# A change to a kernel

A Trainium2 kernel in raw Bass. Each change is traced through the code before it is run; then its result is given, and at the end why.

## The inputs

From the reference program:

~~~python
D_MODEL = 1024
BATCH = 1
SEQ = 512
DEPTH = 1
N_META = 16
HEAD_DIM = 64
SWA_Q_HEADS = D_MODEL // (2 * HEAD_DIM)
SWA_KV_HEADS = max(SWA_Q_HEADS // 4, 1)
SWA_GROUP = SWA_Q_HEADS // SWA_KV_HEADS
FOX_HEADS = D_MODEL // (2 * HEAD_DIM)
SWA_Q_W = SWA_Q_HEADS * HEAD_DIM
SWA_KV_W = SWA_KV_HEADS * HEAD_DIM
FOX_W = FOX_HEADS * HEAD_DIM
D_MIX = SWA_Q_W + FOX_W
OFF_QA = SWA_Q_W
OFF_KA = OFF_QA + SWA_KV_W
OFF_VA = OFF_KA + SWA_KV_W
OFF_QB = OFF_VA + FOX_W
OFF_KB = OFF_QB + FOX_W
OFF_VB = OFF_KB + FOX_W
D_PROJ = OFF_VB + FOX_HEADS
WINDOW = 128
BLOCK = 128
N_BUCKETS = 32
MAX_DISTANCE = 128
D_FF = -(-8 * D_MODEL // (3 * 256)) * 256
EPS = 1e-6
NEG_INF = -1e30
DEPTH_2 = 2
CONF_WIDTH = 512
CONF_KERNEL = 31
SC_WIDTH = 512
SC_KERNEL = 3
MLA_HEADS = 8
QK_NOPE = 64
QK_ROPE = 32
V_HEAD = 64
Q_LORA = 384
KV_LORA = 256
MLA_WIDTH = MLA_HEADS * V_HEAD
ROPE_THETA = 10000.0
Q_BLOCK = 128
N_BRANCH = 3
LN_EPS = 1e-5
RMS_EPS = 1e-6
ADA_SCALE = 0.5
def setup_inputs(seed=0):
    out = dict(first_inputs(seed))
    for name, value in second_inputs(seed + 1).items():
        if name != "x":
            out[name + "_2"] = value
    return out
def setup_inputs(seed=0):
    import zlib
    import numpy as np
    out = dict(_drawn_inputs(seed))
    spreads = {}
    factors = {'sinks': 8.0,
     'b_ada_2': 4.742,
     'conv_a_w_2': 3.335,
     'conv_a_b_2': 8.0,
     'ln_a_g_2': 8.0,
     'ln_a_b_2': 8.0,
     'w_a_out_2': 3.112,
     'q_norm_g_2': 8.0,
     'kv_norm_g_2': 8.0,
     'w_uq_2': 8.0,
     'w_ukv_2': 5.327,
     'w_c_out_2': 5.282}
    for name, (base, spread) in spreads.items():
        noise = np.random.default_rng([zlib.crc32(name.encode()), seed]).standard_normal(out[name].shape)
        drawn = base * np.exp(spread * noise) if base else spread * noise
        out[name] = __import__('jax').numpy.asarray(drawn.astype(out[name].dtype))
    for name, factor in factors.items():
        out[name] = (out[name] * factor).astype(out[name].dtype)
    return out
~~~

## The kernel

This version passes the check below. Parts that the changes do not touch are left out, as marked.

~~~python
import math
from contextlib import ExitStack
import numpy as np
import concourse.bass as bass
from concourse import mybir
ALU = mybir.AluOpType
ACT = mybir.ActivationFunctionType
AX = mybir.AxisListType
F32 = mybir.dt.float32
F32R = mybir.dt.float32r
I32 = mybir.dt.int32
P = 128
T = 512
NM = 16
D = 1024
KD = D // P
DH = 64
HEADS = 8
FF = 2816
KF = FF // P
NB = T // P
LAYERS = 2
CA, TAPS, CB = 512, 31, 3
KC = CA // P
BIG = 1e30
DEEPNORM_ALPHA = (2 * LAYERS) ** 0.25
MLA_SCALE = (64 + 32) ** -0.5
# ... lines 28 to 33 left out
S_IN, S_OUT, S_GU, S_DOWN = 0, 9, 13, 35
SLOTS1 = 46
# ... lines 36 to 38 left out
N_SLOTS = SLOTS1 + LAYERS * SLOTS2
ROW_W, ROW_M = 384, 272
ROW = ROW_W + ROW_M
V_BADA, V_CAW = 0, 24
V_CAB = V_CAW + KC * TAPS
V_LAG, V_LAB = V_CAB + KC, V_CAB + 2 * KC
# ... lines 45 to 51 left out
class Tally:
    def __init__(self, base=0):
        self.base, self.n = base, 0
    def add(self, k=1):
        self.n += k
    def val(self, extra=0):
        return self.base + (self.n + extra)
class Fills:
    def __init__(self, base0=0, base1=0):
        self.f = [Tally(base0), Tally(base1)]
    def take(self, b):
        self.f[b].add()
        return self.f[b].val()
class Chain:
    def __init__(self, eng, sem, base=0):
        self.eng, self.sem, self.base, self.n = eng, sem, base, 0
    def mark(self, ins):
        ins.then_inc(self.sem, 1)
        self.n += 1
        return self.n
    def need(self, mark):
# ... lines 73 to 86 stand in the diff
DENSE_STEPS = KD * (Q2_TILES + QA_TILES) + 4 * OF_TILES
FIRST_STEPS = 4
def dense_until(u):
    q2 = KD * Q2_TILES
# ... lines 91 to 99 left out
        return t, i % KD, KD, S_Q2 + t // 2, t % 2
    t = (i - n1) // 4
    return Q2_TILES + QA_TILES + t, (i - n1) % 4, 4, S_OF + t // 4, t % 4
def tiles_ended(u):
# ... lines 104 to 110 stand in the diff
        at = [base]
        def sb_at(name, shape, dt, offset):
            assert offset + 4 * int(np.prod(shape[1:])) <= nc.sbuf_usable_end // 32 * 32, name
            return nc.alloc_sbuf_tensor_at(name, shape, dt, offset=offset)
        def sb(name, shape, dt=F32, offset=None):
            if offset is not None:
                at[0] = offset
            t = sb_at(name, shape, dt, at[0])
            at[0] += (4 * int(np.prod(shape[1:])) + 31) // 32 * 32
            return t
        def sem(name):
            return ctx.enter_context(nc.semaphore(name))
        h = sb("h", [P, KD, T])
        o_xh = at[0]
        Xh = sb("Xh", [P, KD, T], F32R)
        o_xl = at[0]
        Xl = sb("Xl", [P, KD, T], F32R)
        Xf = sb_at("Xf", [P, KD, T], F32, o_xl)
# ... lines 129 to 132 left out
        ident = sb("ident", [P, P])
        ones = sb("ones", [P, P])
        mask = sb("mask", [P, NM + 384 + P])
        vec1 = sb("vec1", [P, 4 * KD])
        vec2 = sb("vec2", [P, LAYERS, NV2])
        ropec = sb("ropec", [P, 4])
        ada = sb("ada", [P, LAYERS * 24])
        eps = sb("eps", [P, 2])
        pos = sb_at("pos", [P, T], I32, at[0])
        rope_q = sb("rope_q", [P, T])
        o_sq = at[0]
        sq = sb("sq", [P, 2, T])
        acc = sb("acc", [P, T])
        R = sb("R", [P, T])
        tmp = sb("tmp", [P, 2, T])
        nmax = sb("nmax", [P, 4])
        rsum = sb("rsum", [P, 4])
# ... lines 150 to 155 stand in the diff
        Qa = sb("Qa", [P, 4, T])
        o_kb = at[0]
        Kb = sb("Kb", [P, HEADS, NM + T])
        Ka = sb("Ka", [P, NM + T])
        V = sb("V", [P, NB, 640])
        Vm = sb("Vm", [NM, 640])
        y1 = sb_at("y1", [P, KD, T], F32, o_qb)
        fox_h = [sb_at(f"fox_h{i}", [P, T], F32R, o_kb + 8 * (NM + T) * i) for i in range(4)]
        fox_l = [sb_at(f"fox_l{i}", [P, T], F32R, o_kb + 8 * (NM + T) * i + 4 * T) for i in range(4)]
        oh = [t[:, :] for t in fox_h] + [Xh[:, 4 + i, :] for i in range(4)]
        ol = [t[:, :] for t in fox_l] + [Xl[:, 4 + i, :] for i in range(4)]
# ... lines 167 to 205 left out
        act_h = sb("act_h", [P, 4, T], F32R)
        act_l = sb("act_l", [P, 4, T], F32R)
        ada_w = sb("ada_w", [P, 2, D])
        cact = sb("cact", [P, D])
        sgate = sb("sgate", [P, 2, T])
        ada_prod = sb("ada_prod", [P, D], offset=R0 + KF * 4 * T)
# ... lines 212 to 226 left out
        lat = sb("lat", [P, 5, T], offset=o_ain)
        lat_h = sb("lat_h", [P, 5, T], F32R, offset=o_pc)
        lat_l = sb("lat_l", [P, 5, T], F32R)
        krope = sb("krope", [P, 2, T])
# ... lines 231 to 247 left out
        ps = ctx.enter_context(nc.psum_tensor("ps", [P, 8 * T], F32))
        def bank(b, n=T, p0=0, p1=P, c0=0):
            return ps[p0:p1, b * T + c0:b * T + c0 + n]
        def vec(L, c):
            return vec2[:, bass.ds(L, 1), c]
        B_O, B_ST = 6, 7
# ... lines 254 to 260 left out
        w_lo_done = sem("w_lo_done")
        tile_full = sem("tile_full")
        slot_done = sem("slot_done")
        bank_read = [sem("bank_read0"), sem("bank_read1")]
# ... lines 265 to 270 stand in the diff
        lo_done = sem("lo_done")
        dve_own = sem("dve_own")
        act_own = sem("act_own")
        init_done = sem("init_done")
# ... lines 275 to 305 left out
        pt_done = sem("pt_done")
        pv_done = sem("pv_done")
        o_hi = sem("o_hi")
        o_lo = sem("o_lo")
# ... lines 310 to 316 stand in the diff
        ada_done = sem("ada_done")
        ada_copied = sem("ada_copied")
        pos_in = sem("pos_in")
        ang_done = sem("ang_done")
# ... lines 321 to 338 left out
        ln_out = sem("ln_out")
        h_scaled = sem("h_scaled")
        scratch = nc.dram_tensor("bias_scratch", (HEADS, P * ROW + ROW), F32, kind="Internal").ap()
        block = ctx.enter_context(nc.Block())
        N_CONST = 8
        @block.sync
        def _(sp):
            for i in range(4):
# ... lines 347 to 361 stand in the diff
        def _(pool):
            for dst, src in ((ident, "ident"), (mask, "mask"), (vec1, "vec1"), (vec2, "vec2"), (ropec, "ropec"),
                             (cum_tri, "cum_tri")):
                view = dst[:, :, :] if len(dst.shape) == 3 else dst[:, :]
                pool.dma_start(view, a[src]).then_inc(consts_in, 16)
            pool.dma_start(bfb[:, :], a["b_forget"].partition_broadcast(P)).then_inc(consts_in, 16)
            pool.dma_start(sinkb[:, :], a["sinks"].partition_broadcast(P)).then_inc(consts_in, 16)
            pool.dma_start(pos[:, :], a["positions"].partition_broadcast(P)).then_inc(pos_in, 16)
            def add_up(n, norm, tiles):
                if not (isinstance(norm, int) and norm == 0):
                    pool.wait_ge(consts_in, 16 * N_CONST)
                    pool.wait_ge(sum_full, norm)
                (first, s0, c0), (second, s1, c1) = tiles[:2]
                pool.wait_ge(s0, c0)
                pool.wait_ge(s1, c1)
                nc.gpsimd.tensor_tensor(acc[:, :], first, second, ALU.add).then_inc(sq_added, 2)
                for j, (src, ready, count) in enumerate(tiles[2:]):
                    pool.wait_ge(ready, count)
                    pool.wait_ge(sq_added, n + (j + 2))
                    nc.gpsimd.tensor_tensor(acc[:, :], acc[:, :], src, ALU.add).then_inc(sq_added, 1)
            def squares(k0, n, ready):
                return [(sq[:, (k0 + j) % 2, :], sq_ready, ready + (j + 1)) for j in range(n)]
            def add_squares(norm):
                add_up(KD * norm, norm, squares(0, KD, KD * norm))
# ... lines 386 to 391 left out
            def skew(dst, c0, n):
                src = scratch[:, c0:c0 + P * (ROW - 1)].rearrange("h (p r) -> p h r", r=ROW - 1)[:, :, 0:n]
                pool.dma_start(dst, src).then_inc(bias_in, 16)
            skew(bias0[:, :, 0:NM], ROW_W + P - 1 + P, NM)
            skew(bias0[:, :, NM:NM + P], P - 1 + P, P)
            skew(bias1[:, :, 0:NM], ROW_W + P - 1, NM)
            skew(bias1[:, :, NM:NM + 2 * P], P - 1, 2 * P)
            pool.wait_ge(cum_done, 2)
# ... lines 400 to 421 stand in the diff
                add_up(n, norm, squares(0, 3, nsq))
                add_up(n + 3, norm + 1, squares(1, 2, nsq + 3))
                pool.wait_ge(aug_in, 32)
                pool.wait_ge(kpe_both, L + 1)
                pool.wait_ge(sq_added, n + 5)
                pool.sem_inc(pool_step, 1)
                nc.gpsimd.tensor_copy(K[DH:P, :, :], krope[DH:P, 0:1, :].to_broadcast([DH, HEADS, T])
                                      ).then_inc(kpe_spread, 1)
                pool.wait_ge(kpe_spread, L + 1)
                add_up(n + 5, norm + 2, [(cacc[:, j, :], conv_done, KC * L + (j + 1)) for j in range(KC)])
                add_up(n + (5 + KC), norm + 3, squares(0, KC, nsq + 5))
# ... lines 433 to 437 left out
        def _(pe):
            def wait_fill(fills, b):
                v = fills.f[b].val()
                if not (isinstance(v, int) and v == 0):
                    pe.wait_ge(bank_read[b], v)
                fills.take(b)
            def mm3(o_, whi, wlo, xhi, xlo, start, stop):
                nc.tensor.matmul(o_, whi, xhi, start=start, stop=False)
                nc.tensor.matmul(o_, whi, xlo, start=False, stop=False)
                return nc.tensor.matmul(o_, wlo, xhi, start=False, stop=stop)
            def keep_busy(n, o_, cols=P):
                for _ in range(n):
                    nc.tensor.matmul(o_, ident[:, :], mask[:, 0:cols], start=True, stop=True)
            def w(g, c0, n=P):
                return w_hi[:, g % NBUF, c0:c0 + n], w_lo[:, g % NBUF, c0:c0 + n]
            def pair_tile(g, j, fills, xwait=None):
                wait_fill(fills, j)
                for k in range(KD):
                    if xwait is not None:
                        pe.wait_ge(*xwait(k))
                    whi, wlo = w(g, k * 2 * P + j * P)
                    last = mm3(bank(j), whi, wlo, Xh[:, k, :], Xl[:, k, :], k == 0, k == KD - 1)
                return last
            def meta_tile(g, j, b):
                for k in range(KD):
                    whi, wlo = w(g, k * 2 * P + j * P)
                    last = mm3(bank(b, NM), whi, wlo, Mh[:, k, :], Ml[:, k, :], k == 0, k == KD - 1)
                return last
            def pair_slot(g, fills, xwait=None):
                pe.wait_ge(w_lo_done, g + 1)
                for j in range(2):
                    last = pair_tile(g, j, fills, xwait if j == 0 else None)
                    last.then_inc(tile_full if j == 0 else slot_done, 1)
            def sums(norm, n_added):
                pe.wait_ge(sq_added, n_added)
                if not (isinstance(norm, int) and norm == 0):
                    pe.wait_ge(rt_done, norm)
                nc.tensor.matmul(bank(B_ST), ones[:, :], acc[:, :], start=True, stop=True).then_inc(sum_full, 1)
# ... lines 476 to 636 left out
            def dense(until):
                nonlocal done
                for i in range(done, until):
# ... lines 640 to 643 left out
                    if g < S_OF:
                        whi, wlo = w(g, k * 2 * P + j * P)
                        xh, xl = Xh[:, k, :], Xl[:, k, :]
                    else:
                        if tile == Q2_TILES + QA_TILES:
                            pe.wait_ge(o_lo, k + 1)
                        whi, wlo = w(g, k * T + j * P)
# ... lines 651 to 658 left out
            for b in range(2):
                pe.wait_ge(bank_read[b], fills.f[b].val())
# ... lines 661 to 670 left out
            for g in range(S_OW, S_GU):
                pe.wait_ge(w_lo_done, g + 1)
                for j in range(4):
                    wait_fill(fills, j % 2)
                    for k in range(4):
                        if g == S_OW and j == 0:
                            pe.wait_ge(o_lo, 4 + k + 1)
# ... lines 678 to 723 stand in the diff
                for s in range(2):
                    g = G + (L_UQ + s)
                    pe.wait_ge(w_lo_done, g + 1)
                    if s == 0:
                        pe.wait_ge(lo_done, split0 + (KD + 3))
                    for j in range(4):
                        wait_fill(fills, j % 2)
                        for k in range(3):
                            whi, wlo = w(g, k * 4 * P + j * P)
                            last = mm3(bank(j % 2), whi, wlo, lat_h[:, k, :], lat_l[:, k, :], k == 0, k == 2)
                        last.then_inc(slot_done if j == 3 else tile_full, 1)
                g = G + L_UKV
                pe.wait_ge(w_lo_done, g + 1)
                pe.wait_ge(lo_done, split0 + (KD + 5))
                for j in range(4):
                    wait_fill(fills, j % 2)
                    for k in range(2):
                        whi, wlo = w(g, k * 4 * P + j * P)
                        last = mm3(bank(j % 2), whi, wlo, lat_h[:, 3 + k, :], lat_l[:, 3 + k, :], k == 0, k == 1)
                    last.then_inc(tile_full, 1)
                for t in range(NB):
                    wait_fill(fills, t % 2)
                    for k in range(2):
                        whi, wlo = w(g, D + k * T, T)
# ... lines 748 to 785 left out
                def y_slot(s, yh, yl, ready):
                    pe.wait_ge(w_lo_done, G + (s + 1))
                    for j in range(4):
                        wait_fill(fills, j % 2)
                        for k in range(KC):
                            if j == 0:
                                pe.wait_ge(lo_done, split0 + (ready - KC + 1 + k))
                            whi, wlo = w(G + s, k * 4 * P + j * P)
                            last = mm3(bank(j % 2), whi, wlo, yh[:, k, :], yl[:, k, :], k == 0, k == KC - 1)
                        last.then_inc(slot_done if j == 3 else tile_full, 1)
# ... lines 796 to 801 left out
                for s in range(4):
                    pair_slot(G + (L_M + 12 + s), fills)
                    if s < 2:
                        sums(nsum + (2 + s), nadd + (5 + KC * (s + 1)))
                for s in range(2):
                    y_slot(L_M + 16 + s, ya_h, ya_l, KD + 5 + 3 * KC)
                for s in range(4):
                    pair_slot(G + (L_WO + s), fills,
                              xwait=(lambda k: (lo_done, split0 + (KD + 5 + 3 * KC + k + 1))) if s == 0 else None)
                sums(nsum + 4, nadd + (5 + 2 * KC + KD))
                sums(nsum + 5, nadd + (5 + 2 * KC + 2 * KD))
                assert fills.f[0].n == FILL2 and fills.f[1].n == FILL2, (fills.f[0].n, fills.f[1].n)
        @block.scalar
        def _(sc):
# ... lines 816 to 822 stand in the diff
                    sc.wait_ge(slot_done, g - NBUF + 1)
                c = slice(0, SLOT) if part is None else slice(part * SLOT // 4, (part + 1) * SLOT // 4)
                last = act_(w_hi[:, g % NBUF, c], w_raw[:, g % NBUF, c], ACT.Copy)
                last.then_inc(w_hi_done, 4 if part is None else 1)
            def square(src, n, k, width=D):
                if not (isinstance(n, int) and n < 2):
                    sc.wait_ge(sq_added, n - 1)
                act_(sq[:, k % 2, :], src, ACT.Square, scale=width ** -0.5).then_inc(sq_ready, 1)
            def root(norm, e=0):
                sc.wait_ge(sum_full, norm + 1)
                act_(R[:, :], bank(B_ST), ACT.Sqrt, bias=eps[:, e:e + 1]).then_inc(rt_done, 1)
            def hi(dst, n, k, src=None):
                sc.wait_ge(t_ready, n + 1)
                act_(dst, tmp[:, k % 2, :] if src is None else src, ACT.Copy).then_inc(hi_done, 1)
            def full(tf, g, last):
                if last:
                    sc.wait_ge(slot_done, g + 1)
                else:
                    tf.add()
                    sc.wait_ge(tile_full, tf.val())
# ... lines 843 to 919 left out
            def exp_unit(u):
# ... lines 921 to 923 left out
                c0 = (3 + 2 * (u % 2)) * T - (NM if not swa and b == 3 else 0)
# ... lines 925 to 943 left out
            def out_hi(i):
# ... lines 945 to 947 left out
                act_(oh[i], bank(B_O + i % 2), ACT.Copy).then_inc(o_hi, 1)
            def dense_read(t):
# ... lines 950 to 954 left out
                elif t < Q2_TILES + QA_TILES:
                    act_(Qa[:, t - Q2_TILES, :], bank(t % 2), ACT.Copy, scale=-0.125).then_inc(bank_read[t % 2], 1)
                else:
                    act_(y1[:, t - Q2_TILES - QA_TILES, :], bank(t % 2), ACT.Copy).then_inc(bank_read[t % 2], 1)
            sc.wait_ge(aug_in, 32)
            exp_unit(0)
            for u in range(UNITS):
# ... lines 962 to 965 left out
                    dense_read(t)
                if u in SPLITS:
                    slot_hi(*SPLITS[u])
# ... lines 969 to 998 stand in the diff
                    sc.wait_ge(slot_done, q + (S_DOWN - 1))
                for kk in range(2):
                    act_(act_h[:, 2 * (q % 2) + kk, :], act[:, 2 * q + kk, :], ACT.Copy).then_inc(ah_done, 1)
# ... lines 1002 to 1021 stand in the diff
                split0 = SP1 + SP2 * L
                nsum = NORM1 + NORM2 * L
                nadd = SQ1 + SQ2 * L
# ... lines 1025 to 1038 stand in the diff
                sc.wait_ge(kpe_done, L + 1)
                act_(krope[96:P, 0, :], krope[64:96, 0, :], ACT.Copy).then_inc(kpe_both, 1)
                next_hi(L_CG + 1)
                for j in range(2):
                    full(tf, G + L_CG, j == 1)
                    act_(cg[:, j, :], bank(j), ACT.Silu).then_inc(bank_read[j], 1)
                root(nsum + 1)
                for j in range(3, 5):
                    hi(lat_h[:, j, :], split0 + (KD + j), KD + j)
                next_hi(L_CG + 2)
                for j in range(2):
                    full(tf, G + (L_CG + 1), j == 1)
                    act_(cg[:, 2 + j, :], bank(j), ACT.Silu).then_inc(bank_read[j], 1)
# ... lines 1052 to 1055 left out
                for j in range(4):
                    full(tf, G + L_UKV, False)
                    for e in range(2):
                        last = act_(K[0:DH, 2 * j + e, :], bank(j % 2, T, DH * e, DH * (e + 1)), ACT.Copy,
                                    scale=-MLA_SCALE)
# ... lines 1061 to 1076 left out
                for hd in range(HEADS):
                    if hd < 6:
                        next_hi(L_A + hd + 1)
                    for b in range(NB):
                        n = P * (b + 1)
                        sc.wait_ge(max2_done, U0 + (NB * hd + b + 1))
                        act_(Pc[:, P * tri(b):P * tri(b) + n], bank(2 + b, n), ACT.Exp, scale=-1.0,
                             bias=nmax[:, b:b + 1], accum_out=rsum[:, b:b + 1]).then_inc(exp2_done, 1)
# ... lines 1085 to 1118 left out
                for s in range(4):
# ... lines 1120 to 1124 left out
                    if s == 1:
                        root(nsum + 3, 1)
                        for t in range(KC):
                            sc.wait_ge(ln_mid, (KC + KD) * L + (t + 1))
                            act_(cacc[:, t, :], cacc[:, t, :], ACT.Silu, scale=vec(L, V_LAG + t),
                                 bias=vec(L, V_LAB + t)).then_inc(ya_act, 1)
# ... lines 1131 to 1133 left out
                for s in range(2):
                    next_hi(L_M + 17 + s)
                    tf.add(3)
                    for j in range(4 * s, 4 * s + 4):
                        sc.wait_ge(t_ready, split0 + (KD + 17 + j + 1))
                        act_(Xh[:, j, :], m[:, j, :], ACT.Copy).then_inc(hi_done, 1)
# ... lines 1140 to 1146 left out
                for j in range(KD):
                    sc.wait_ge(ln_mid, (KC + KD) * L + (KC + j + 1))
                    act_(h[:, j, :], h[:, j, :], ACT.Identity, scale=vec(L, V_LG + j), bias=vec(L, V_LB + j)
                         ).then_inc(ln_out, 1)
                assert tf.n == TF2, tf.n
        @block.vector
        def _(ve):
            own = Chain(ve, dve_own)
            def tt(o_, a_, b_, op):
                return nc.vector.tensor_tensor(o_, a_, b_, op)
            def ts(o_, a_, s1, s2, op0, op1=None):
                return nc.vector.tensor_scalar(o_, a_, s1, s2, op0, op1) if op1 is not None else \
                    nc.vector.tensor_scalar(o_, a_, s1, s2, op0)
# ... lines 1160 to 1166 stand in the diff
                last = tt(w_lo[:, g % NBUF, c], w_raw[:, g % NBUF, c], w_hi[:, g % NBUF, c], ALU.subtract)
                if part in (None, 3):
                    last.then_inc(w_lo_done, 1)
            def rest(n, k, xh, xl, src=None):
                ve.wait_ge(hi_done, n + 1)
                tt(xl, tmp[:, k % 2, :] if src is None else src, xh, ALU.subtract).then_inc(lo_done, 1)
            def split(items, n0, k0):
                for i, (pre, _, _) in enumerate(items):
                    if not (isinstance(n0, int) and n0 + i < 2):
                        ve.wait_ge(lo_done, n0 + (i - 1))
                    pre(tmp[:, (k0 + i) % 2, :]).then_inc(t_ready, 1)
# ... lines 1178 to 1180 left out
            def split_input(pre, n0):
                for j in range(KD):
                    pre(Xf[:, j, :], j).then_inc(t_ready, 1)
                    if j:
                        rest(n0 + (j - 1), 0, Xh[:, j - 1, :], Xl[:, j - 1, :], src=Xf[:, j - 1, :])
                rest(n0 + (KD - 1), 0, Xh[:, KD - 1, :], Xl[:, KD - 1, :], src=Xf[:, KD - 1, :])
            def inv_root(norm):
                ve.wait_ge(rt_done, norm + 1)
                own.link(nc.vector.reciprocal(R[:, :], R[:, :]))
            def full(tf, g, last):
                if last:
                    ve.wait_ge(slot_done, g + 1)
                else:
                    tf.add()
                    ve.wait_ge(tile_full, tf.val())
# ... lines 1196 to 1276 left out
            def max_unit(u):
# ... lines 1278 to 1287 left out
                c0 = (3 + 2 * (u % 2)) * T - (NM if u < UNITS // 2 and b == 3 else 0)
# ... lines 1289 to 1291 left out
            def norm_unit(u):
# ... lines 1293 to 1299 left out
                ts(Pr[:, u % 3, 0:n], Pr[:, u % 3, 0:n], rinv[:, k:k + 1], None, ALU.mult).then_inc(p_done, 1)
            def out_lo(i):
                ve.wait_ge(o_hi, i + 1)
                tt(ol[i], bank(B_O + i % 2), oh[i], ALU.subtract).then_inc(o_lo, 1)
            max_unit(0)
            for u in range(UNITS):
# ... lines 1306 to 1309 left out
                if u + 1 < UNITS:
                    max_unit(u + 1)
                if u in SPLITS:
                    slot_lo(*SPLITS[u])
# ... lines 1314 to 1357 stand in the diff
                    r = 2 * (q % 2) + kk
# ... lines 1359 to 1379 stand in the diff
                own = Chain(ve, dve_own, OWN1 + OWN2 * L)
                tf = Tally(TF1 + TF2 * L)
                G = SLOTS1 + SLOTS2 * L
                split0 = SP1 + SP2 * L
                nsum = NORM1 + NORM2 * L
                bf = Fills(FILL1[0] + FILL2 * L, FILL1[1] + FILL2 * L)
                def next_lo(s):
# ... lines 1387 to 1400 stand in the diff
                own.link(tt(krope[64:96, 0, :], krope[64:96, 0, :], krope[64:96, 1, :], ALU.add))
                ts(krope[64:96, 0, :], krope[64:96, 0, :], -MLA_SCALE, None, ALU.mult).then_inc(kpe_done, 1)
                def latents(norm, j0, j1, g0):
                    inv_root(norm)
                    split([((lambda o_, j=j: stt(o_, lat[:, j, :], vec(L, g0 + j - j0), R[:, :], ALU.mult, ALU.mult)),
                            lat_h[:, j, :], lat_l[:, j, :]) for j in range(j0, j1)], split0 + (KD + j0), KD + j0)
                latents(nsum, 0, 3, V_QG)
                next_lo(L_CG + 1)
                latents(nsum + 1, 3, 5, V_KG)
                next_lo(L_CG + 2)
# ... lines 1411 to 1413 left out
                for s in range(2):
                    next_lo(L_UQ + s + 1)
                    for j in range(4):
                        full(tf, G + (L_UQ + s), j == 3)
                        tt(Q[:, 4 * s + j, :], bank(j % 2), rope_q[:, :], ALU.mult).then_inc(bank_read[j % 2], 1)
# ... lines 1419 to 1726 left out
~~~

## The check

Each version is built for the chip and then run in the instruction-level simulator with its race detector on. The run must end, and the outputs must be finite and agree with the reference within bounds. A version can fail by a data race, a semaphore race, a deadlock, NaN or inf, wrong values, a read of memory that it has not written, or a refusal by the build. The simulator fills memory that was never written with NaN and refuses most reads of bytes that still belong to an earlier tile. The race detector takes semaphore waits and drains, with what follows from them, as order. Queue order serves between TensorE's matmuls and transposes, except in the row-tile case below; on another engine it does not order a compute instruction's write after an earlier compute instruction's read, whatever the distance. It also counts as data races, when nothing orders them, two engines on one PSUM bank and 32-partition quadrant, reads included; two matmuls from different row tiles of one tiling mode into one bank and quadrant; and two Pool instructions in which different Q7 cores both read or both write the same 16 partitions, the cores being counted from each operand's start partition. A wait on an engine's compute instruction covers its earlier compute instructions. Most reads of SBUF or PSUM bytes last written under another tensor's name are refused, padding included.

## Change 1, to the kernel above

~~~diff
--- before.py
+++ after.py
@@ -73,14 +73,14 @@
         self.eng.wait_ge(self.sem, self.base + mark)
     def link(self, ins):
         self.need(self.mark(ins))
-TF1, TF2 = 3 + NB + 1 + 3 + 6 + 6 + KF, 66
+TF1, TF2 = 3 + NB + 1 + 3 + 6 + 6 + KF + KD - 1, 66
 FILL1 = (5 + 3 + 4 + 4 + KF + 1, 4 + 3 + 4 + 4 + KF + 1)
 FILL2 = 55
 SQ1, SQ2 = 4 * KD, 5 + 2 * KC + 2 * KD
 SQUARES2 = 5 + KC + KD
 NORM1, NORM2 = 4, 6
 SP1, SP2 = 2 * KD, KD + 5 + 3 * KC + KD
-OWN1, OWN2 = 134, 177
+OWN1, OWN2 = 164, 177
 UNITS = 2 * HEADS * NB
 S_Q2, S_QA, S_OF, S_OW = 6, 7, 9, 11
 Q2_TILES, QA_TILES, OF_TILES = 2, 4, 8
@@ -104,7 +104,7 @@
     return [dense_step(i)[0] for i in range(dense_until(u - 1), dense_until(u))
             if dense_step(i)[1] == dense_step(i)[2] - 1]
 SPLITS = {u0 + 2 * k: (g, k) for u0, g in ((1, 7), (9, 8), (18, 9), (31, 10), (44, 11), (55, 12)) for k in range(4)}
-def program(nc, a, out, block1_only=False):
+def program(nc, a, out):
     ctx = ExitStack()
     with ctx:
         base = (nc.sbuf_base + 31) // 32 * 32
@@ -150,6 +150,9 @@
         rinv = sb("rinv", [P, 4])
         esink = sb("esink", [P, 4])
         ada_sum = sb("ada_sum", [P, 2])
+        rs = sb("rs", [P, NB])
+        ri = sb("ri", [P, NB])
+        warm = sb("warm", [P, 1])
         R0 = at[0]
         o_qb = at[0]
         Qb = sb("Qb", [P, HEADS, T])
@@ -265,6 +268,9 @@
         sq_ready = sem("sq_ready")
         sq_added = sem("sq_added")
         sum_full = sem("sum_full")
+        diag_done = sem("diag_done")
+        r_spread = sem("r_spread")
+        sgate_done = sem("sgate_done")
         rt_done = sem("rt_done")
         t_ready = sem("t_ready")
         hi_done = sem("hi_done")
@@ -310,7 +316,6 @@
         ah_done = sem("ah_done")
         al_done = sem("al_done")
         down_read = sem("down_read")
-        h_done = sem("h_done")
         adaw_in = [sem("adaw_in0"), sem("adaw_in1")]
         c_in = sem("c_in")
         cact_done = sem("cact_done")
@@ -347,15 +352,11 @@
                 sp.dma_start(h[:, 2 * i:2 * i + 2, :], a["xT"][:, 2 * i:2 * i + 2, :]).then_inc(x_in[i], 16)
             def load(g):
                 sp.dma_start(w_raw[:, g % NBUF, :], a["w"][g, :, :]).then_inc(w_landed[g % NBUF], 16)
-            n_slots = SLOTS1 if block1_only else N_SLOTS
-            for g in range(n_slots):
+            for g in range(N_SLOTS):
                 if g >= NBUF:
                     sp.wait_ge(slot_done, g - NBUF + 1)
                 load(g)
-            if block1_only:
-                sp.wait_ge(h_done, 2 * KD)
-            else:
-                sp.wait_ge(ln_out, LAYERS * KD)
+            sp.wait_ge(ln_out, LAYERS * KD)
             sp.dma_start(out, h[:, :, :]).then_inc(out_done, 16)
             sp.wait_ge(out_done, 16)
         @block.gpsimd
@@ -400,22 +401,22 @@
             pool.wait_ge(rows_out, 1)
             pool.dma_start(Kb[64:65, :, :], cum[:, :]).then_inc(aug_in, 16)
             pool.dma_start(Qb[65:66, :, :], ncum[:, NM:NM + T]).then_inc(aug_in, 16)
-            if not block1_only:
-                pool.wait_ge(slot_done, S_OW + 1)
-                pool.dma_start(cact[:, :], a["c"].partition_broadcast(P)).then_inc(c_in, 16)
-                def load_ada(t):
-                    pool.dma_start(ada_w[:, t % 2, :], a["w_ada"][t, :, :]).then_inc(adaw_in[t % 2], 16)
-                for t in range(2):
-                    load_ada(t)
-            add_squares(1)
+            pool.wait_ge(slot_done, S_OW + 1)
+            pool.dma_start(cact[:, :], a["c"].partition_broadcast(P)).then_inc(c_in, 16)
+            def load_ada(t):
+                pool.dma_start(ada_w[:, t % 2, :], a["w_ada"][t, :, :]).then_inc(adaw_in[t % 2], 16)
+            for t in range(2):
+                load_ada(t)
+            def add_early_squares(norm, late):
+                add_up(KD * norm, norm, squares(0, KD - late, KD * norm))
+                pool.wait_ge(sum_full, norm + 1)
+                pool.sem_inc(sq_added, late)
+            add_early_squares(1, 1)
             add_squares(2)
-            if not block1_only:
-                for t in range(2, LAYERS * 24):
-                    pool.wait_ge(ada_done, t)
-                    load_ada(t)
-            add_squares(3)
-            if block1_only:
-                return
+            for t in range(2, LAYERS * 24):
+                pool.wait_ge(ada_done, t)
+                load_ada(t)
+            add_early_squares(3, 2)
             for L in range(LAYERS):
                 n, norm = SQ1 + SQ2 * L, NORM1 + NORM2 * L
                 nsq = SQ1 + SQUARES2 * L
@@ -678,46 +679,99 @@
                         whi, wlo = w(g, k * T + j * P)
                         last = mm3(bank(j % 2), whi, wlo, oh[4 + k], ol[4 + k], k == 0, k == 3)
                     last.then_inc(slot_done if j == 3 else tile_full, 1)
-            keep_busy(4, bank(B_O), T)
-            sums(1, 2 * KD)
-            keep_busy(10, bank(B_O), T)
+            def token_sums(norm, n_added, late, b):
+                pe.wait_ge(sq_added, n_added)
+                pe.wait_ge(rt_done, norm)
+                for t in range(NB):
+                    nc.tensor.matmul(bank(b, 1, c0=t), acc[:, t * P:(t + 1) * P], ones[:, 0:1], start=t == 0, stop=False)
+                for i in late:
+                    pe.wait_ge(sq_ready, KD * norm + i + 1)
+                    for t in range(NB):
+                        last = nc.tensor.matmul(bank(b, 1, c0=t), sq[:, i % 2, t * P:(t + 1) * P], ones[:, 0:1],
+                                                start=False, stop=i == KD - 1 and t == NB - 1)
+                last.then_inc(sum_full, 1)
+            def spread(n, b):
+                pe.wait_ge(diag_done, n)
+                for t in range(NB):
+                    last = nc.tensor.matmul(bank(b, P, c0=P * t), ones[:, :], tmp[:, 1, t * P:(t + 1) * P],
+                                            start=True, stop=True)
+                last.then_inc(r_spread, 1)
+            def two_slots(g, ready):
+                pe.wait_ge(w_lo_done, g + 2)
+                for k in range(KD):
+                    pe.wait_ge(lo_done, ready + k + 1)
+                    for i in range(4):
+                        whi, wlo = w(g + i // 2, k * 2 * P + i % 2 * P)
+                        last = mm3(bank(i), whi, wlo, Xh[:, k, :], Xl[:, k, :], k == 0, k == KD - 1)
+                        if k == KD - 1:
+                            last.then_inc(tile_full if i % 2 == 0 else slot_done, 1)
+            token_sums(1, 2 * KD - 1, (KD - 1,), B_ST)
+            keep_busy(1, bank(B_O), T)
+            spread(1, 5)
+            keep_busy(3, bank(B_O), T)
+            for b in range(2):
+                wait_fill(fills, b)
+            two_slots(S_GU, KD)
             sums(2, 3 * KD)
-            keep_busy(10, bank(B_O), T)
-            for k in range(KD):
-                pe.wait_ge(lo_done, KD + k + 1)
-            for g in range(S_GU, S_DOWN):
-                pair_slot(g, fills)
+            for b in range(2):
+                fills.f[b].add(1)
+            for g in range(S_GU + 2, S_DOWN):
+                pe.wait_ge(w_lo_done, g + 1)
+                for j in range(2):
+                    pe.wait_ge(bank_read[j], fills.f[j].val(-1))
+                    fills.take(j)
+                    for k in range(KD):
+                        whi, wlo = w(g, k * 2 * P + j * P)
+                        last = mm3(bank(2 * ((g - S_GU) % 2) + j), whi, wlo, Xh[:, k, :], Xl[:, k, :],
+                                   k == 0, k == KD - 1)
+                    last.then_inc(tile_full if j == 0 else slot_done, 1)
             for b in range(2):
                 wait_fill(fills, b)
             def down_slot(q):
                 g = S_DOWN + q
                 pe.wait_ge(w_lo_done, g + 1)
-                for kk in range(2):
-                    pe.wait_ge(al_done, 2 * q + kk + 1)
+                def product(kk, j):
                     r = 2 * (q % 2) + kk
+                    whi, wlo = w(g, kk * D + j * P)
+                    return mm3(bank(j), whi, wlo, act_h[:, r, :], act_l[:, r, :],
+                               q == 0 and kk == 0, q == KF // 2 - 1 and kk == 1)
+                if q < KF // 2 - 1:
+                    for kk in range(2):
+                        pe.wait_ge(al_done, 2 * q + kk + 1)
+                        for j in range(KD):
+                            last = product(kk, j)
+                    last.then_inc(slot_done, 1)
+                else:
+                    pe.wait_ge(al_done, 2 * q + 2)
                     for j in range(KD):
-                        whi, wlo = w(g, kk * D + j * P)
-                        last = mm3(bank(j), whi, wlo, act_h[:, r, :], act_l[:, r, :],
-                                   q == 0 and kk == 0, q == KF // 2 - 1 and kk == 1)
-                last.then_inc(slot_done, 1)
+                        product(0, j)
+                        product(1, j).then_inc(tile_full if j < KD - 1 else slot_done, 1)
             pe.wait_ge(rt_done, 3)
             for q in range(KF // 2):
                 down_slot(q)
             pe.wait_ge(down_read, KD - 2)
-            sums(3, 4 * KD)
+            token_sums(3, 4 * KD - 2, (KD - 2, KD - 1), 4)
+            keep_busy(1, bank(B_O), T)
+            spread(2, 5)
+            keep_busy(3, bank(B_O), T)
             assert (fills.f[0].n, fills.f[1].n) == FILL1, (fills.f[0].n, fills.f[1].n)
-            if block1_only:
-                return
             for L in range(LAYERS):
                 fills = Fills(FILL1[0] + FILL2 * L, FILL1[1] + FILL2 * L)
                 G = SLOTS1 + SLOTS2 * L
                 nsum = NORM1 + NORM2 * L
                 nadd = SQ1 + SQ2 * L
                 split0 = SP1 + SP2 * L
-                for s in range(3):
-                    pair_slot(G + s, fills, xwait=(lambda k: (lo_done, split0 + (k + 1))) if s == 0 else None)
-                    if s == 1:
-                        sums(nsum, nadd + 3)
+                for b in range(2):
+                    wait_fill(fills, b)
+                two_slots(G, split0)
+                sums(nsum, nadd + 3)
+                pe.wait_ge(w_lo_done, G + 3)
+                for j in range(2):
+                    fills.f[j].add(2)
+                    for k in range(KD):
+                        whi, wlo = w(G + 2, k * 2 * P + j * P)
+                        last = mm3(bank(4 + j), whi, wlo, Xh[:, k, :], Xl[:, k, :], k == 0, k == KD - 1)
+                    last.then_inc(tile_full if j == 0 else slot_done, 1)
                 pair_slot(G + L_CG, fills)
                 sums(nsum + 1, nadd + 5)
                 pair_slot(G + (L_CG + 1), fills)
@@ -816,7 +870,7 @@
             def act_(o_, i_, f, **kw):
                 return nc.scalar.activation(o_, i_, f, **kw)
             def slot_hi(g, part=None):
-                if g >= (SLOTS1 if block1_only else N_SLOTS):
+                if g >= N_SLOTS:
                     return
                 sc.wait_ge(w_landed[g % NBUF], 16 * (g // NBUF + 1))
                 if g >= NBUF:
@@ -969,30 +1023,37 @@
                 if u % (2 * NB) == 1 and u > 1:
                     out_hi(u // (2 * NB) - 1)
             out_hi(7)
+            def token_root(norm, b):
+                sc.wait_ge(sum_full, norm + 1)
+                act_(rs[:, :], bank(b, NB), ACT.Sqrt, bias=eps[:, 0:1]).then_inc(rt_done, 1)
+            act_(warm[:, :], eps[:, 0:1], ACT.Sqrt)
             for s in range(S_OW, S_GU):
-                if s == S_OW:
-                    slot_hi(S_GU)
                 for j in range(4):
                     full(tf, s, j == 3)
                     n = 4 * (s - S_OW) + j
                     sc.wait_ge(bank_read[j % 2], FILL1[j % 2] - KF - 4 + n // 2)
                     square(y1[:, n, :], KD + n, n)
-            root(1)
+                    if n == 2:
+                        slot_hi(S_GU)
+                    if n == KD - 2:
+                        slot_hi(S_GU + 1)
+            token_root(1, B_ST)
             for j in range(KD):
-                sc.wait_ge(h_done, j + 1)
+                sc.wait_ge(t_ready, KD + j + 1)
+                act_(Xh[:, j, :], h[:, j, :], ACT.Identity, scale=vec1[:, 2 * KD + j:2 * KD + j + 1]
+                     ).then_inc(hi_done, 1)
                 square(h[:, j, :], 2 * KD + j, j)
+            slot_hi(S_GU + 2)
             root(2)
-            for j in range(KD):
-                hi(Xh[:, j, :], KD + j, j, Xf[:, j, :])
-            if not block1_only:
-                sc.wait_ge(c_in, 16)
-                act_(cact[:, :], cact[:, :], ACT.Silu).then_inc(cact_done, 1)
+            sc.wait_ge(c_in, 16)
+            act_(cact[:, :], cact[:, :], ACT.Silu).then_inc(cact_done, 1)
             f0, f1 = FILL1[0] - KF, FILL1[1] - KF
             for t in range(KF):
-                slot_hi(S_GU + t + 1)
-                sc.wait_ge(tile_full, tf.val(1 + t))
+                if t:
+                    slot_hi(S_GU + t + 2)
+                sc.wait_ge(bank_read[0], f0 + t)
                 sc.wait_ge(bank_read[1], f1 - 2 + t)
-                act_(sgate[:, t % 2, :], bank(0), ACT.Silu).then_inc(bank_read[0], 1)
+                act_(sgate[:, t % 2, :], tmp[:, t % 2, :], ACT.Silu).then_inc(sgate_done, 1)
             tf.add(KF)
             def down_hi(q):
                 if q >= 2:
@@ -1002,20 +1063,16 @@
             sc.wait_ge(bank_read[1], FILL1[1] - 1)
             for q in range(KF // 2):
                 if q:
-                    slot_hi(S_DOWN + q)
+                    slot_hi(S_DOWN + q + 1)
                 down_hi(q)
-            if not block1_only:
-                slot_hi(SLOTS1)
-            sc.wait_ge(slot_done, SLOTS1)
-            if not block1_only:
-                sc.wait_ge(ada_done, 2 * KF + 1)
+            act_(warm[:, :], eps[:, 0:1], ACT.Sqrt)
             for j in range(KD):
+                full(tf, SLOTS1 - 1, j == KD - 1)
                 square(bank(j), 3 * KD + j, j)
-                act_(y[:, j, :], bank(j), ACT.Copy).then_inc(bank_read[j] if j < 2 else down_read, 1)
-            root(3)
+                if j == KD - 2:
+                    slot_hi(SLOTS1 + 1)
+            token_root(3, 4)
             assert tf.n == TF1, tf.n
-            if block1_only:
-                return
             for L in range(LAYERS):
                 G = SLOTS1 + SLOTS2 * L
                 tf = Tally(TF1 + TF2 * L)
@@ -1025,14 +1082,17 @@
                 b1 = FILL1[1] + FILL2 * L
                 def next_hi(s):
                     slot_hi(G + s)
+                if L:
+                    next_hi(1)
                 for j in range(KD):
                     hi(Xh[:, j, :], split0 + j, j, Xf[:, j, :])
+                next_hi(2)
                 for k in range(5):
-                    if k % 2 == 0:
-                        next_hi(k // 2 + 1)
+                    if k == 4:
+                        next_hi(3)
                     full(tf, G + k // 2, k % 2 == 1)
-                    square(bank(k % 2), nadd + k, k, 3 * P if k < 3 else 2 * P)
-                    act_(lat[:, k, :], bank(k % 2), ACT.Copy).then_inc(bank_read[k % 2], 1)
+                    square(bank(k), nadd + k, k, 3 * P if k < 3 else 2 * P)
+                    act_(lat[:, k, :], bank(k), ACT.Copy).then_inc(bank_read[k % 2], 1)
                 root(nsum)
                 for j in range(3):
                     hi(lat_h[:, j, :], split0 + (KD + j), KD + j)
@@ -1160,7 +1220,7 @@
             def stt(o_, a_, s_, b_, op0, op1):
                 return nc.vector.scalar_tensor_tensor(o_, a_, s_, b_, op0, op1)
             def slot_lo(g, part=None):
-                if g >= (SLOTS1 if block1_only else N_SLOTS):
+                if g >= N_SLOTS:
                     return
                 ve.wait_ge(w_hi_done, 4 * g + (4 if part is None else part + 1))
                 c = slice(0, SLOT) if part is None else slice(part * SLOT // 4, (part + 1) * SLOT // 4)
@@ -1314,44 +1374,56 @@
                 if u % (2 * NB) == 3 and u > 3:
                     out_lo(u // (2 * NB) - 1)
             out_lo(7)
-            tf.n = TF1 - KF - (S_GU - S_OW) * 3
+            tf.n = TF1 - (KD - 1) - KF - (S_GU - S_OW) * 3
             for s in range(S_OW, S_GU):
-                if s == S_OW:
-                    slot_lo(S_GU)
                 for j in range(4):
                     full(tf, s, j == 3)
                     n = 4 * (s - S_OW) + j
                     tt(y1[:, n, :], bank(j % 2), y1[:, n, :], ALU.add).then_inc(bank_read[j % 2], 1)
-            def add_norm(norm, g0, y):
-                inv_root(norm)
-                for j in range(KD):
-                    own.link(stt(tmp[:, j % 2, :], y[:, j, :], vec1[:, g0 + j:g0 + j + 1], R[:, :],
-                                 ALU.mult, ALU.mult))
-                    tt(h[:, j, :], h[:, j, :], tmp[:, j % 2, :], ALU.add).then_inc(h_done, 1)
-            add_norm(1, KD, y1)
+                    if n == 2:
+                        slot_lo(S_GU)
+            slot_lo(S_GU + 1)
+            def token_roots(norm, n):
+                ve.wait_ge(rt_done, norm + 1)
+                own.link(nc.vector.reciprocal(ri[:, :], rs[:, :]))
+                for t in range(NB):
+                    last = ts(tmp[:, 1, t * P:(t + 1) * P], ident[:, :], ri[:, t:t + 1], None, ALU.mult)
+                last.then_inc(diag_done, 1)
+                ve.wait_ge(r_spread, n)
+            def raw_rest(j):
+                ve.wait_ge(hi_done, KD + j + 1)
+                stt(Xl[:, j, :], h[:, j, :], vec1[:, 2 * KD + j:2 * KD + j + 1], Xh[:, j, :], ALU.mult, ALU.subtract
+                    ).then_inc(lo_done, 1)
+            token_roots(1, 1)
+            for j in range(KD):
+                own.link(stt(tmp[:, j % 2, :], y1[:, j, :], vec1[:, KD + j:KD + j + 1], bank(5), ALU.mult, ALU.mult))
+                tt(h[:, j, :], h[:, j, :], tmp[:, j % 2, :], ALU.add).then_inc(t_ready, 1)
+                if j:
+                    raw_rest(j - 1)
+            raw_rest(KD - 1)
+            slot_lo(S_GU + 2)
             inv_root(2)
-            split_input(lambda o_, j: stt(o_, h[:, j, :], vec1[:, 2 * KD + j:2 * KD + j + 1], R[:, :],
-                                          ALU.mult, ALU.mult), KD)
-            if not block1_only:
-                ve.wait_ge(cact_done, 1)
+            ve.wait_ge(cact_done, 1)
             def ada_column(t, half, par, prod):
                 ve.wait_ge(adaw_in[par], 16 * half + 16)
                 ve.wait_ge(ada_done, t + 1)
                 nc.vector.tensor_tensor_reduce(prod, ada_w[:, par, :], cact[:, :], 1.0, 0.0, ALU.mult, ALU.add,
                                                ada_sum[:, par:par + 1]).then_inc(ada_done, 1)
                 ve.wait_ge(ada_done, t + 2)
-                nc.vector.tensor_copy(ada[:, t:t + 1] if isinstance(t, int) else ada[:, bass.ds(t, 1)],
-                                      ada_sum[:, par:par + 1]).then_inc(ada_copied, 1)
+                nc.vector.tensor_copy(ada[:, t:t + 1], ada_sum[:, par:par + 1]).then_inc(ada_copied, 1)
             f0, f1 = FILL1[0] - KF, FILL1[1] - KF
             for t in range(KF):
-                slot_lo(S_GU + t + 1)
-                ve.wait_ge(bank_read[0], f0 + t)
+                full(tf, S_GU + t, False)
+                b = 2 * (t % 2)
+                tt(tmp[:, t % 2, :], bank(b), R[:, :], ALU.mult).then_inc(bank_read[0], 1)
+                if t:
+                    slot_lo(S_GU + t + 2)
+                ve.wait_ge(sgate_done, t + 1)
+                own.link(tt(sgate[:, t % 2, :], sgate[:, t % 2, :], R[:, :], ALU.mult))
                 ve.wait_ge(slot_done, S_GU + t + 1)
-                tt(act[:, t, :], sgate[:, t % 2, :], bank(1), ALU.mult).then_inc(bank_read[1], 1)
-                if not block1_only:
-                    for c in (2 * t, 2 * t + 1):
-                        ada_column(c, c // 2, c % 2, ada_prod[:, :])
-            tf.add(KF)
+                tt(act[:, t, :], sgate[:, t % 2, :], bank(b + 1), ALU.mult).then_inc(bank_read[1], 1)
+                for c in (2 * t, 2 * t + 1):
+                    ada_column(c, c // 2, c % 2, ada_prod[:, :])
             def down_lo(q):
                 for kk in range(2):
                     ve.wait_ge(ah_done, 2 * q + kk + 1)
@@ -1359,21 +1431,29 @@
                     tt(act_l[:, r, :], act[:, 2 * q + kk, :], act_h[:, r, :], ALU.subtract).then_inc(al_done, 1)
             for q in range(KF // 2):
                 if q:
-                    slot_lo(S_DOWN + q)
+                    slot_lo(S_DOWN + q + 1)
                 down_lo(q)
-            if not block1_only:
-                slot_lo(SLOTS1)
-            if not block1_only:
-                for t in range(2 * KF, 24 * LAYERS):
-                    ada_column(t, t // 2, t % 2, sgate[:, :, :].rearrange("p a n -> p (a n)"))
-                ve.wait_ge(ada_copied, 24 * LAYERS)
-                for l in range(LAYERS):
-                    own.link(tt(ada[:, 24 * l:24 * l + 24], ada[:, 24 * l:24 * l + 24], vec2[:, l, V_BADA:V_BADA + 24],
-                                ALU.add))
-                    own.link(ts(ada[:, 24 * l + 8:24 * l + 16], ada[:, 24 * l + 8:24 * l + 16], 1.0, None, ALU.add))
-            add_norm(3, 3 * KD, y)
-            if block1_only:
-                return
+            for t in range(2 * KF, 24 * LAYERS):
+                ada_column(t, t // 2, t % 2, sgate[:, :, :].rearrange("p a n -> p (a n)"))
+            ve.wait_ge(ada_copied, 24 * LAYERS)
+            for l in range(LAYERS):
+                own.link(tt(ada[:, 24 * l:24 * l + 24], ada[:, 24 * l:24 * l + 24], vec2[:, l, V_BADA:V_BADA + 24],
+                            ALU.add))
+                own.link(ts(ada[:, 24 * l + 8:24 * l + 16], ada[:, 24 * l + 8:24 * l + 16], 1.0, None, ALU.add))
+            for j in range(KD):
+                full(tf, SLOTS1 - 1, j == KD - 1)
+                ts(y[:, j, :], bank(j), vec1[:, 3 * KD + j:3 * KD + j + 1], None, ALU.mult
+                   ).then_inc(bank_read[j] if j < 2 else down_read, 1)
+            slot_lo(SLOTS1 + 1)
+            ve.wait_ge(down_read, KD - 2)
+            token_roots(3, 2)
+            for j in range(KD):
+                own.link(tt(tmp[:, j % 2, :], y[:, j, :], bank(5), ALU.mult))
+                own.link(tt(h[:, j, :], h[:, j, :], tmp[:, j % 2, :], ALU.add))
+                ts(Xf[:, j, :], h[:, j, :], ada[:, 8 + j:9 + j], ada[:, j:j + 1], ALU.mult, ALU.add).then_inc(t_ready, 1)
+                if j:
+                    rest(SP1 + j - 1, 0, Xh[:, j - 1, :], Xl[:, j - 1, :], src=Xf[:, j - 1, :])
+            rest(SP1 + KD - 1, 0, Xh[:, KD - 1, :], Xl[:, KD - 1, :], src=Xf[:, KD - 1, :])
             assert own.n == OWN1, ('own1', own.n)
             assert tf.n == TF1, tf.n
             for L in range(LAYERS):
@@ -1387,14 +1467,15 @@
                     slot_lo(G + s)
                 def ada_col(c):
                     return ada[:, bass.ds(24 * L + c, 1)]
-                ve.wait_ge(h_done, 2 * KD)
-                split_input(lambda o_, j: ts(o_, h[:, j, :], ada_col(8 + j), ada_col(j), ALU.mult, ALU.add), split0)
-                for s in range(3):
+                if L:
+                    next_lo(1)
+                    split_input(lambda o_, j: ts(o_, h[:, j, :], ada_col(8 + j), ada_col(j), ALU.mult, ALU.add), split0)
+                for s in range(1, 3):
                     next_lo(s + 1)
                 tf.add(3)
                 ve.wait_ge(slot_done, G + 3)
-                tt(krope[64:96, 0, :], bank(1, T, 64, 96), rope_q[64:96, :], ALU.mult)
-                tt(krope[64:96, 1, :], bank(1, T, 96, P), rope_q[96:P, :], ALU.mult).then_inc(bank_read[1], 1)
+                tt(krope[64:96, 0, :], bank(5, T, 64, 96), rope_q[64:96, :], ALU.mult)
+                tt(krope[64:96, 1, :], bank(5, T, 96, P), rope_q[96:P, :], ALU.mult).then_inc(bank_read[1], 1)
                 bf.f[0].add(3)
                 bf.f[1].add(3)
                 ve.wait_ge(bank_read[1], bf.f[1].val())
~~~

### Trace

1. The hunks in order.
- Constants: TF1 gains KD-1=7, OWN1 goes from 134 to 164. FILL1 and SP1 are unchanged.
- `program` loses `block1_only`; SBUF gains rs, ri (NB=4 columns) and warm (1 column) before R0.
- Semaphores diag_done, r_spread, sgate_done are new; h_done goes.
- SP: the load loop is unconditional.
- Pool: `add_early_squares(1, 1)` and `(3, 2)` add fewer squares and bump sq_added by `late`.
- PE: token_sums, spread and two_slots use banks 0-5 and 7; the gate loop uses banks 0-3; the down projection ends per tile; layer start uses banks 0-5.
- ACT: token_root, raw Xh from h, the gate from tmp, squares of down banks, layer-start banks 0-4.
- DVE: token_roots, raw_rest, a gate scaled by R, y scaled by g, layer 0 split moved up, krope from bank 5.

2. Own count. The old 134 held two add_norm calls in the changed region: each 1 + 8 links = 18, plus inv_root(2) = 1, plus ada 2·2 = 4. The new code has token_roots(1) 1 + 8, inv_root(2) 1, gate links 22, ada 4, token_roots(3) 1 + 16, total 53. The old total is 18+1+4 = 23. The difference is 30, and 134+30 = 164. It agrees.

3. tile_full count. New increments: the last down slot gives KD-1=7. two_slots gives 2 tile_full (i=0, 2) and 2 slot_done; later gate slots one each, KF=22 in all. DVE: `tf.n = TF1 - 7 - 22 - 6`, then 3+3 in O, 22 in gate, 7 in down: TF1. ACT: O 6, `tf.add(KF)`, 7. Both close.

4. Fills. bank_read per bank in the gate: DVE gives one to bank_read[0] and one to bank_read[1] per t. PE takes: `wait_fill` once each before two_slots, then add(1) each, then 20 takes each: 22. Then wait_fill: 23 = KF + 1. FILL1 ends in KF+1, so it agrees. Down gives bank_read[j] for j<2 and down_read 6 for j=2..7, matching `down_read, KD-2`.
Gate slot at t=2 waits `fills.f[j].val(-1)`. After two_slots, n = f0+1 (wait_fill's take) + 1 = f0+2, where f0 = FILL1[0]-KF. With n0 fills before the gate, n0 = FILL1[0]-23, since reads equal fills. f0 = n0+1, the read count after t=0. After add, n = n0+2; val(-1) = n0+1, which means t=0 read. Banks 0 and 1 are refilled after t=0 is read. That is right.

5. Does two_slots find banks 2, 3 free? They last served the attention, read long before; PE waits on o_lo and p_done consumption and bank_read of the O slots. Their last score reads (ACT exp, DVE max) precede the transposes and PV, whose outputs PE waits for through o_lo 8. Closed. Bank 5 for spread(1) likewise served attention; `o_lo` from out_lo(7) follows it. keep_busy uses bank 6 (B_O), read by out_hi/out_lo(6) earlier; closed.

6. token_sums(1): PE matmul writes bank 7 columns 0..3. acc[:, t·128:...] is stationary with K=128, M=128 and moving ones[:,0:1]: output is 128 partitions × 1. The first has start=True, which clears bits over the bank; t=1..3 with start=False find clear bits and overwrite. Then sq adds. The Trainium skill's PSUM page states this for one `first_mm` per bank and quadrant. Bank 7 was last read by root(0); PE waits rt_done ≥ norm. acc and ones are F32, sq is F32. Are they legal together? The old sums used ones with acc in F32. Closed.
acc is complete at sq_added 15: n=8; seven tiles give 2+5 = 7. Then Pool waits sum_full ≥ 2 and adds 1 to make 16. sum_full ≥ norm+1 = 2 follows token_sums(1). Closed.

7. Squares. `square(y1, KD+n)` waits sq_added ≥ KD+n-1. For n=7: 14, meaning sq[5]'s add is done. Norm 2 j=0: n=16, waits 15, overwriting sq[0], last holding item 6, which is added at 15. Closed. j=1: n=17, waits 16, overwriting sq[1], which PE read as item 7; sq_added 16 comes after sum_full 2. Closed.
Norm 3: items 6 and 7 are late. square(24+6) waits sq_added 29, item 4 consumed: 2+3=5 added at n=24 gives 29. Item 7 waits 30, item 5 added: 30. Total 30 = 4·KD-2, which PE awaits. Layer 0 square k=0: n = nadd = 32, waits 31; Pool adds 2 after sum_full 4, so 30→32 only after PE finished. Closed. Pool's layer add_up first waits sum_full 4. add_up(n=16) for norm 2 waits sum_full ≥ 2 before overwriting acc; closed.

8. sq_added is incremented by `pool.sem_inc(sq_added, late)` and by tensor_tensor; ordering: the preceding add, its completion is observed through PE's wait on sq_added 15 and sum_full. Ordered.

9. token_root: ACT reads bank 7 cols 0..3 after sum_full 2 and writes rs, rt_done to 2. DVE reciprocal, link, four `ts` into tmp[:,1,:]. tmp's earlier users: SPLITS, ended long before. Diag_done 1 on the last ts covers earlier ones. PE spread: ones.T @ diag gives 1/rms of each token on every partition, bank 5. r_spread 1; DVE waits n=1. Then j=1 overwrites tmp[:,1,:], which PE has read; closed. Old rs reads on norm 3: ACT writes rs again after DVE reciprocal 1; ACT waits sum_full 4, which follows much DVE work. Closed.

10. Add loop 1: stt writes tmp[j%2], link, tt reads tmp into h. The stt at j=2 overwrites tmp[0] read by tt at j=0. This write-after-read on DVE needs a wait: raw_rest(0) at j=1 waits hi_done KD+1, which follows t_ready KD+1 from tt j=0. At j=2's stt, raw_rest(0) has run; closed. For j=3, tmp[1] was read by tt j=1, raw_rest(1) closes it; also the link at j=2.
ACT writes Xh[j] from h after t_ready; t_ready base: split 0 gave 8, so KD+j+1 fits. Xh[4..7] were read as oh by PE in O slots; ACT's write follows slot_done of S_OW slots. y1 and Xl similarly. Xh = F32R(h·g); Xl = h·g − Xh. Norm 2's R factor is deferred: gate = silu(R·bank), up × R. That is the same value.

11. Does the next write collide with y? y and lat names lie on omitted offsets; the changed access is DVE writing y[j], formerly ACT after `square`. Down bank j is now read by ACT square and DVE ts at once. Both wait `full(tf, SLOTS1-1, j == KD-1)`: same tile_full. 

12. Is anything ordering ACT's `square(bank(j))` against DVE's `ts(y, bank(j))`? The two engines each wait only tile_full, and read the same bank on 128 partitions. The check counts reads too, and the Trainium skill's PSUM page says ACT-read with VectorE-read on one bank × quadrant raises PSUM_COLLISION. In the old code ACT did both, and DVE none. ACT: `full`, then `sc.wait_ge(sq_added, n-1)`, then the act on bank j. DVE: `full`, then ts on bank j with bank_read or down_read. No wait in ACT mentions bank_read or down_read for j, and no wait in this DVE loop mentions sq_ready. For j=0, both wait tile_full TF1-6. ACT's wait sq_added 23 is long met. DVE might be late, delayed by ada columns, but nothing makes that order. Could Pool order it? Pool's adds follow sq_ready, and DVE does not wait for them before its ts. So both reads of bank 0 are unordered.

13. A check whether the comparable passing lines avoid this: O slots have `sc.wait_ge(bank_read[j % 2], ...)`, ACT after DVE; the gate has ACT reading tmp rather than the bank, and layer start has ACT only. The gate and O phases are thus careful, the down phase is not. PE also: token_sums(3) writes bank 4 after `down_read` 6, and after sq_ready 32 only for the late items; start writes after sq_added 30, which covers ACT's square of banks 0..5, bank 4 included. spread(2) writes bank 5 after diag_done; closed.

14. Remaining places. sgate: ACT writes sgate[t%2] after bank_read[1] f1-2+t, act t-2 done; DVE's link then multiply. tmp[t%2] at t+2 is written after sgate_done t+1 was awaited. Layer-0 waits: two_slots takes banks 0, 1 via wait_fill, banks 2, 3 through down_read; bank 4 of slot 2 was read by token_root before rt_done 4, awaited by `sums`; bank 5's reads end before lo_done. Weight slots prefetch ahead, and slot_hi waits slot_done by NBUF; its value is in omitted lines.

15. The finding is the pair in step 12: ACT and DVE read down banks 0-7, all quadrants, with nothing between them. It holds on every schedule as an unordered pair, and nothing before it blocks the run, since counts in steps 2-4 close. The forecast is a data race through a PSUM bank conflict.

Verdict before the run: it fails with a data race (chance of passing: 7 in 100).

### Result

The version failed with a data race.

~~~text
PsumBankConflict: PSUM bank conflict (core 0): DVE READ(ps) and the earlier Activation READ(ps) both use PSUM bank 0, partitions 0-31, and nothing orders them: the earlier instruction is Activation instruction #460 and engine DVE is only synchronized with Activation instructions through #458.
Prior Instruction I-10339 : ACT Activation wait:S[sq_added]>=23 out=[dt.float32@sq_66_set:[[1024, 128], [1, 512]]] in=[dt.float32@ps_set:[[4096, 128], [1, 512]], 0, 0.03125, 0] func=ActivationFunctionType.Square  update:S[sq_ready]++1
Current Instruction I-12718 : DVE TensorScalarPtr wait:S[tile_full]>=46 out=[dt.float32@y_125_set:[[4096, 128], [1, 512]]] in=[dt.float32@ps_set:[[4096, 128], [1, 512]], dt.float32@vec1_59_set+24:[[32, 128], [1, 1]]] op0=AluOpType.mult reverse0=False op1=AluOpType.bypass reverse1=False apply_transpose=False is_tensor_scalar_addr=False is_scalar_tensor_tensor=False is_tensor_tensor_scan=False negate_second_output=False  update:S[bank_read0]++1
~~~

## Trying a fix

Step 12 found this: ACT `square(bank(0))`, waiting `sq_added>=23`, against DVE `ts` into `y[:, 0, :]`, waiting `tile_full>=46`. A repair that keeps the two engines' reads must order them for every j. DVE can wait on `sq_ready` at 3 * KD + j + 1, which makes its read release cover both.

~~~diff
--- before.py
+++ after.py
@@ -1443,4 +1443,5 @@
             for j in range(KD):
                 full(tf, SLOTS1 - 1, j == KD - 1)
+                ve.wait_ge(sq_ready, 3 * KD + j + 1)
                 ts(y[:, j, :], bank(j), vec1[:, 3 * KD + j:3 * KD + j + 1], None, ALU.mult
                    ).then_inc(bank_read[j] if j < 2 else down_read, 1)
~~~

Squares of norms 0 to 2 leave `sq_ready` at 24, so item j brings it to 25 + j, the awaited count. ACT never waits for `bank_read` or `down_read` in this loop, and Pool has its `ada_done` counts before DVE enters it, so no cycle forms. No count or space changes. The remaining risk is the left-out placement of `y`: its first tiles are now written while the last down slot still runs. That keeps some doubt on an otherwise likely pass. Chance of passing: 80 in 100.

The patched version passed the check.

The pass confirms that the added wait removes the reported conflict and that the run still ends with correct values. It cures the fault. The wait names only the pair's semaphore, but through it DVE also comes after what ACT's `square` waited for, Pool's adds behind `sq_added` included. The left-out placement of `y` raised no fault. The forecast's "now written while the last down slot still runs" describes change 1's per-tile release, not the patch. The pass settles nothing about the chip.

## Why change 1 failed

The deciding rule is in the check's description and the message: two engines on one PSUM bank and quadrant conflict, reads included. Before the change ACT did both the square and the copy to `y`, in one queue; the change gave the write of `y`, and so its read of the bank, to DVE.

A chip can be harmed where the two reads overlap in time: the Trainium skill's PSUM page reports ScalarE-read with VectorE-read on one bank and quadrant raising `PSUM_COLLISION`, status 1004, with mostly wrong data. This kernel on a chip: not run.

The trace in hindsight. Step 12 decided it, and the message names its pair, its bank and the two waits, `sq_added` at 23 and `tile_full` at 46. Its "each wait only tile_full" is too narrow: j = 7 waits `slot_done`, and ACT also waits `sq_added`, as the step itself goes on to say.

Step 4 is false at "n = f0+1 (wait_fill's take) + 1 = f0+2": the count before the gate is f0-1, so it is f0 after the take and f0+1 after the add. The step's next sentences, in n0, are right.

Step 9 is false at "tmp's earlier users: SPLITS": SPLITS feed `slot_hi` and `slot_lo`, which touch `w_raw`, `w_hi` and `w_lo`, not `tmp`.

Step 6 is false at "Bank 7 was last read by root(0)": `out_hi(7)` and `out_lo(7)` read `bank(B_O + i % 2)`, which is bank 7, after that. PE's wait for `o_lo` 8 in the O slots orders those reads, so the conclusion stands.

Step 13's "layer start has ACT only" holds for banks 0-4 alone: DVE reads bank 5 there for `krope`. No bank is shared.

Step 5 on banks 2, 3 and 5 and step 14 on NBUF lean on left-out lines. The patched version keeps those accesses and passes, which settles them for the simulator only. The trace named no second fault.

To carry over. When part of the work on a matmul result moves from one engine to another, check whether both engines now read the same PSUM bank after one shared wait. Where the two share a 32-partition quadrant, a read against a read there needs order between the engines, from waits or drains and what follows from them.
